# A change to a kernel

A Trainium2 kernel in raw Bass. Each change is traced through the code before it is run; then its result is given, and at the end why.

## The inputs

From the reference program:

~~~python
D_MODEL = 1024
BATCH = 1
SEQ = 1024
DEPTH = 1
DEC_BATCH = 8
DEC_SEQ = 4
PAST_LEN = 1024
PAGE_SIZE = 128
A_HEADS = 8
A_HEAD_DIM = 64
A_ROT_DIM = A_HEAD_DIM // 4
A_PATTERNS = ((128, 1), (512, 4), (2048, 16))
A_MAX_WINDOW = 2048
A_WIDTH = A_HEADS * A_HEAD_DIM
B_HEADS = 8
B_NOPE_DIM = 64
B_ROPE_DIM = 32
B_V_DIM = 64
B_Q_LORA = 384
B_KV_LORA = 256
D_FF = 4 * D_MODEL
PLE_DIM = 256
ROPE_THETA = 500000.0
RMS_EPS = 1e-6
Q_BLOCK = 128
IN_SPLITS = (A_WIDTH, A_WIDTH, A_WIDTH, B_Q_LORA, B_KV_LORA, B_ROPE_DIM, D_MODEL, D_MODEL)
D_IN = sum(IN_SPLITS)
kernel_name = 'hybrid_dilated_mla_decoder_step'
_drawn_inputs = setup_inputs
def setup_inputs(seed: int = 0) -> dict:
    key = jax.random.key(seed)
    ks = jax.random.split(key, 26)
    n_pages = PAST_LEN // PAGE_SIZE
    n_used = DEC_BATCH * n_pages
    n_phys = (5 * n_used + 3) // 4
    wb = min(A_MAX_WINDOW, PAST_LEN)
    f32 = jnp.float32
    def nrm(k, shape, scale=1.0):
        return jax.random.normal(k, shape, f32) * scale
    def gain(k, shape):
        return 1.0 + 0.05 * jax.random.normal(k, shape, f32)
    page_table = jax.random.permutation(ks[6], n_phys)[:n_used].reshape(DEC_BATCH, n_pages).astype(jnp.int32)
    return {
        'x_prompt': nrm(ks[0], (BATCH, SEQ, D_MODEL)),
        'x_sample': nrm(ks[1], (DEC_BATCH, DEC_SEQ, D_MODEL)),
        'cache_win_k': nrm(ks[2], (DEPTH, DEC_BATCH, wb, A_HEADS, A_HEAD_DIM)),
        'cache_win_v': nrm(ks[3], (DEPTH, DEC_BATCH, wb, A_HEADS, A_HEAD_DIM)),
        'cache_ckv': nrm(ks[4], (DEPTH, n_phys, PAGE_SIZE, B_KV_LORA)),
        'cache_kpe': nrm(ks[5], (DEPTH, n_phys, PAGE_SIZE, B_ROPE_DIM)),
        'page_table': page_table,
        'p_prompt': nrm(ks[7], (DEPTH, BATCH, SEQ, PLE_DIM)),
        'p_sample': nrm(ks[8], (DEPTH, DEC_BATCH, DEC_SEQ, PLE_DIM)),
        'g_mix': gain(ks[9], (DEPTH, D_MODEL)),
        'w_in': nrm(ks[10], (DEPTH, D_MODEL, D_IN), D_MODEL ** -0.5),
        'g_q': gain(ks[11], (DEPTH, B_Q_LORA)),
        'w_uq': nrm(ks[12], (DEPTH, B_Q_LORA, B_HEADS * (B_NOPE_DIM + B_ROPE_DIM)), B_Q_LORA ** -0.5),
        'g_kv': gain(ks[13], (DEPTH, B_KV_LORA)),
        'w_uk': nrm(ks[14], (DEPTH, B_KV_LORA, B_HEADS, B_NOPE_DIM), B_KV_LORA ** -0.5),
        'w_uv': nrm(ks[15], (DEPTH, B_KV_LORA, B_HEADS, B_V_DIM), B_KV_LORA ** -0.5),
        'w_oa': nrm(ks[16], (DEPTH, A_WIDTH, D_MODEL), A_WIDTH ** -0.5),
        'w_ob': nrm(ks[17], (DEPTH, B_HEADS * B_V_DIM, D_MODEL), (B_HEADS * B_V_DIM) ** -0.5),
        'w_o': nrm(ks[18], (DEPTH, D_MODEL, D_MODEL), D_MODEL ** -0.5),
        'g_ffn': gain(ks[19], (DEPTH, D_MODEL)),
        'w_up': nrm(ks[20], (DEPTH, D_MODEL, D_FF), D_MODEL ** -0.5),
        'w_down': nrm(ks[21], (DEPTH, D_FF, D_MODEL), D_FF ** -0.5),
        'g_ple': gain(ks[22], (DEPTH, D_MODEL)),
        'w_ple_gate': nrm(ks[23], (DEPTH, D_MODEL, D_MODEL), D_MODEL ** -0.5),
        'w_ple': nrm(ks[24], (DEPTH, PLE_DIM, D_MODEL), PLE_DIM ** -0.5),
        'g_final': gain(ks[25], (D_MODEL,)),
    }
def setup_inputs(seed=0):
    import zlib
    import numpy as np
    out = dict(_drawn_inputs(seed))
    spreads = {}
    factors = {'cache_kpe': 3.624, 'g_q': 8.0, 'g_ple': 22.136}
    for name, (base, spread) in spreads.items():
        noise = np.random.default_rng([zlib.crc32(name.encode()), seed]).standard_normal(out[name].shape)
        drawn = base * np.exp(spread * noise) if base else spread * noise
        out[name] = __import__('jax').numpy.asarray(drawn.astype(out[name].dtype))
    for name, factor in factors.items():
        out[name] = (out[name] * factor).astype(out[name].dtype)
    return out
~~~

## The kernel

This version passes the check below. Parts that the changes do not touch are left out, as marked.

~~~python
import itertools
from contextlib import ExitStack
import numpy as np
import concourse.bass as bass
from concourse import mybir
F32 = mybir.dt.float32
F32R = mybir.dt.float32r
I32 = mybir.dt.int32
ALU = mybir.AluOpType
ACT = mybir.ActivationFunctionType
P = 128
D = 1024
SEQ = 1024
NSEQ, TDEC = 8, 4
NS = NSEQ * TDEC
T = SEQ + NS
NT = SEQ // P + 1
ROWS = [P] * (NT - 1) + [NS]
NCH = 3
CH = T // NCH
KD = D // P
# ... lines 22 to 24 left out
QL, KL, RD = 384, 256, 32
BH = E + RD
FF = 4 * D
# ... lines 28 to 37 left out
FLOOR = -3e38
# ... lines 39 to 41 left out
BYTES = 4
# ... lines 43 to 46 left out
RX = RW + 6 * KD * P * BYTES
RM = RX + KD * T * BYTES
TOP = 229368
R_CQ = (TOP - NT * (QL + KL + RD) * BYTES) // 32 * 32 - 64
class Room:
    def __init__(self, nc, start, end=TOP):
        self.nc, self.next, self.end = nc, start, end
    def __call__(self, name, shape, dt=F32):
        size = -(-int(np.prod(shape[1:])) * BYTES // 32) * 32
        assert self.next + size <= self.end, (name, self.next + size, self.end)
        made = self.nc.alloc_sbuf_tensor_at(name, list(shape), dt, offset=self.next)
        self.next += size
        return made
# ... lines 60 to 107 left out
def build(nc, io):
    with ExitStack() as ctx:
        g = Program(nc, io)
        g.stage_sems = []
        def sem(name):
            g.stage_sems.append(nc.alloc_semaphore(name=name))
            return g.stage_sems[-1]
        g.sem = sem
# ... lines 116 to 123 left out
        room = Room(nc, BASE, R1)
# ... lines 125 to 127 left out
        g.gains = room("gains", [P, 4, KD])
        g.rstd_bc = room("rstd_bc", [P, T])
# ... lines 130 to 134 left out
        g.w_loaded = [ctx.enter_context(nc.semaphore(f"w_loaded{j}")) for j in range(2)]
        g.w_hi, g.w_split, g.full, g.free = (
            ctx.enter_context(nc.semaphore(n)) for n in ("w_hi", "w_split", "full", "free"))
        g.copied = ctx.enter_context(nc.semaphore("copied"))
        g.units = g.chunks = g.turns = 0
        room = Room(nc, R1, R2)
        g.h_hi = room("h_hi", [P, KD, T], F32R)
        g.h_lo = room("h_lo", [P, KD, T], F32R)
        room = Room(nc, R_CQ)
# ... lines 144 to 146 left out
        room = Room(nc, R2)
# ... lines 148 to 158 left out
        room = Room(nc, g.room_b, R_CQ)
# ... lines 160 to 167 left out
        room = Room(nc, R1, R2)
# ... lines 169 to 192 left out
def project_natural(g):
    nc = g.nc
    room = Room(nc, R2, R_CQ)
# ... lines 196 to 198 left out
    w_hi = room("wn_hi", [P, 2, KD, 512], F32R)
# ... lines 200 to 217 left out
    room = Room(nc, room_after_nat, x_nat_end)
# ... lines 219 to 243 left out
    steps = [(b, t) for b in range(5) for t in range(NT)]
# ... lines 245 to 253 left out
    with nc.Block() as block:
# ... lines 255 to 491 left out
        def _(dve):
# ... lines 493 to 498 left out
            for t in range(NT):
                for half in range(2):
# ... lines 501 to 504 left out
                    ks = slice(4 * half, 4 * half + 4)
# ... lines 506 to 566 left out
def multiply_chunk(pe, g, bank, j, c, ks, act_hi, act_lo, signal=1):
    out = g.bank[:, bank, :CH]
    cols = slice(c * CH, (c + 1) * CH)
# ... lines 570 to 583 left out
def columns(w, m):
    return w.rearrange("(k p) c -> p k c", p=P)[:, :, bass.ds(m * P, P)]
def in_pairs(eng, n, body, peel=True):
# ... lines 587 to 596 left out
def project_gates(g):
    nc = g.nc
    room = Room(nc, g.gate_split_at + KD * 512 * BYTES, g.room_kept)
# ... lines 600 to 611 left out
    room = Room(nc, g.gate_stage_at + 2 * KD * P * BYTES, g.gate_split_at)
    ring = [room(f"ws_ring{j}", [P, SK, H * E]) for j in range(2)] + ring
    q_rows = room("ws_q_rows", [P, H // 2, NSEQ, NS])
    room = Room(nc, g.ckv_t_at, g.room_b)
# ... lines 616 to 620 left out
    sem = lambda name: g.sem(f"ws_{name}")
# ... lines 622 to 634 left out
    before = lambda n, odd: len(range(odd, n, 2))
# ... lines 636 to 894 left out
def project_latents(g):
    nc = g.nc
    w_uk, cos_b, sin_b, g_q, l_in = g.w_uk_sb, g.cos_b_sb, g.sin_b_sb, g.g_q_sb, g.l_in
    room = Room(nc, R1, R2)
# ... lines 899 to 916 left out
    with nc.Block() as block:
# ... lines 918 to 924 left out
        def _(pool):
            pool.memset(q_nat[:, :, :].rearrange("p b (a e) -> p b a e", e=QW)[:, :, :, BH:P], 0.0).then_inc(clear, 1)
            for t in range(NT):
# ... lines 928 to 944 left out
                if t < NT - 1:
                    hi, lo, w = ((uk_hi, uk_lo, g.w_uk_sb), (uv_hi, uv_lo, g.w_uv_sb))[t // 4]
                    part = (slice(None), t // 2 % 2, slice(t % 2 * 256, t % 2 * 256 + 256))
# ... lines 948 to 951 left out
        def _(pe):
# ... lines 953 to 971 left out
            def queries(t):
                r = ROWS[t]
                pe.wait_ge(cq_lo_s, t + 1)
                for half in range(2):
# ... lines 976 to 978 left out
                    cols = slice(half * QL, (half + 1) * QL)
# ... lines 980 to 1021 left out
            for n in range(H):
# ... lines 1023 to 1028 left out
                cols, heads = slice(half * 512, (half + 1) * 512), slice(pair * P, (pair + 1) * P)
# ... lines 1030 to 1185 left out
def attend_latent(g, ahead):
    nc = g.nc
    room = Room(nc, g.room_b, ahead.start - SEQ * BYTES)
    sem = lambda name: g.sem(f"l_{name}")
# ... lines 1190 to 1196 left out
    steps = [(pair, i) for pair in range(H // 2) for i in reversed(range(NT - 1))]
# ... lines 1198 to 1208 left out
    taken = lambda side, n: side_of[:n].count(side)
# ... lines 1210 to 1215 left out
    with nc.Block() as block:
# ... lines 1217 to 1269 left out
        def _(dve):
            def largest(s, side):
# ... lines 1272 to 1276 left out
                dve.tensor_tensor_reduce(out=prob[:, side, s % 3, :w],
                                         in0=g.bank[:, 2 * side:2 * side + 2, :].rearrange("p a b -> p (a b)")[:, :w],
                                         in1=mask[:, NT - 2 - i:, :].rearrange("p a b -> p (a b)"),
                                         scale=-1.0, scalar=-FLOOR, op0=ALU.add, op1=ALU.min,
# ... lines 1281 to 1332 left out
        room = Room(nc, R2, RW)
# ... lines 1334 to 1361 left out
def attend_window(g, window):
    nc = g.nc
    sem = lambda name: g.sem(f"w_{name}")
# ... lines 1365 to 1375 left out
    steps = [(pair, i) for pair in range(H // 2) for i in reversed(range(NT - 1))]
# ... lines 1377 to 1540 left out
        room = Room(nc, self.start)
# ... lines 1542 to 1557 left out
        at = s * NPAGE + n
# ... lines 1559 to 1585 left out
def attend_latent_sample(g, ahead, window):
    nc = g.nc
    sem = lambda name: g.sem(f"ls_{name}")
    key_t, rope_t, keys, rope, v_new = ahead.key_t, ahead.rope_t, ahead.keys, ahead.rope, ahead.v_new
    room = Room(nc, R1, R1 + H // 2 * T * BYTES)
# ... lines 1591 to 1596 left out
    room = Room(nc, g.room_b + 3 * (NT - 1) * H * E // 2 * BYTES, ahead.start)
# ... lines 1598 to 1608 left out
    done = lambda n, odd: len(range(odd, n, 2))
# ... lines 1610 to 1871 left out
HALF = T // 2
CW = HALF // 2
NP = FF // (2 * P)
Q = 4 * P
PRODUCTS = ("p1", "p2", "p6", "p5", "p7", "p3", "p4")
DOWN = ("d0", "d1", "d2", "d3")
TOKENS = {"p1": 0, "p7": 1, "p6": 2, "p3": 3, "p5": 4, "p2": 5, "p4": 6}
LAST = NP - 1
# ... lines 1880 to 1891 left out
ORDER = program_of_products()
ENTRY = {key: n for n, key in enumerate(ORDER)}
ENDS = list(itertools.accumulate(6 if name in DOWN else 1 for _, name in ORDER))
DONE = dict(zip(ORDER, ENDS))
ENDS_OF_CHUNKS = 6 * sum(name in DOWN for _, name in ORDER)
CHUNK = dict(zip(ORDER, itertools.accumulate([0] + [6 if name in DOWN else 0 for _, name in ORDER[:-1]])))
# ... lines 1898 to 1918 left out
def takes_until(i, label):
    return sum(len(TAKES[j == 0]) for j in range(i)) + TAKES[i == 0].index(label) + 1
# ... lines 1921 to 1926 left out
class Step:
    def __init__(self, g, kind, w, act, out=None, gain=None, per_unit=3):
        self.kind, self.w, self.act, self.out, self.gain, self.per_unit = kind, w, act, out, gain, per_unit
        self.prev = g.steps[-1] if g.steps else None
        self.unit, self.chunk, self.turn, self.part, self.square = g.units, g.chunks, g.turns, g.parts, 2 * NCH * KD
        g.steps.append(self)
# ... lines 1933 to 1936 left out
def run_tail(g):
    nc = g.nc
    room = Room(nc, RM)
    g.out_w = (g.wu_hi, g.wu_lo)
    g.hg, g.tmp = room("f_hg", [P, 2, CH]), room("f_tmp", [P, 2, CH])
    g.gate_in_sb = room("f_gates", [P, 2, 2, CH])
    g.stat, g.root = room("f_stat", [P, NT]), room("y_root", [P, NT])
    room = Room(nc, R2, RW)
    z = (room("z_hi", [P, KD, T], F32R), room("z_lo", [P, KD, T], F32R))
# ... lines 1946 to 1948 left out
        room = low if n < 4 else high
        g.k_hi.append(room(f"k_hi{n}", [P, 4, HALF], F32R))
        g.k_sum.append(Room(nc, room.next)(f"k_sum{n}", [P, 4, HALF]))
        g.k_lo.append(room(f"k_lo{n}", [P, 4, HALF], F32R))
    g.diag = [Room(nc, high.next)("f_diag0", [P, NT, P]), Room(nc, R2)("f_diag1", [P, NT, P])]
    g.a = [(high("a_hi", [P, 2, T], F32R), high("a_lo", [P, 2, T], F32R))]
    room = Room(nc, R2)
# ... lines 1956 to 1962 stand in the diff
    for n in range(3):
        g.e_hi.append(room(f"e_hi{n}", [P, Q], F32R))
        g.e_sum.append(Room(nc, room.next)(f"e_sum{n}", [P, Q]))
        g.e_lo.append(room(f"e_lo{n}", [P, Q], F32R))
    room = Room(nc, R1, R2)
    h3 = g.h3 = (room("h3_hi", [P, KD, T], F32R), room("h3_lo", [P, KD, T], F32R))
    room = Room(nc, R2 + NT * P * BYTES)
    g.total = room("final_total", [P, T])
    g.sig = room("ple_sig", [P, 2, CH])
    g.ple_tmp = room("ple_tmp", [P, 2, CH])
    room = Room(nc, R2 + 4 * T * BYTES, R2 + 12 * T * BYTES)
    g.wp_hi = room("w_ple_hi", [P, 2, D], F32R)
    g.wp = Room(nc, room.next)("w_ple_sb", [P, 2, D])
    g.wp_lo = room("w_ple_lo", [P, 2, D], F32R)
# ... lines 1977 to 1983 stand in the diff
    g.y = Room(nc, R1, R2)("y_nat", [P, NT, D])
    (g.hg_s, g.hi_s, g.lo_s, g.sq_s, g.acc_s, g.clear_s, g.x_in, g.sum_s, g.stat_s, g.mean_s, g.root_s,
     g.diag_s, g.bc_s, g.bc_got, g.p_in, g.wp_in, g.p_hi_s, g.p_lo_s, g.wp_lo_s, g.sig_s, g.px_s, g.pdone_s, g.y_full) = map(g.sem, (
         "t_hg", "t_hi", "t_lo", "t_sq", "t_acc", "t_clear", "t_x_in", "t_sum", "t_stat", "t_mean", "t_root",
         "t_diag", "t_bc", "t_bc_got", "t_p_in", "t_wp_in", "t_p_hi", "t_p_lo", "t_wp_lo", "t_sig", "t_px", "t_pdone", "t_y_full"))
    (g.k_sum_s, g.k_hi_s, g.k_lo_pool, g.k_lo_dve, g.late_hi_s, g.late_lo_dve, g.late_lo_pool) = map(g.sem, (
# ... lines 1990 to 1997 stand in the diff
    y_out = [g.sem(f"y_out{j}") for j in range(3)]
    g.parts = 0
    g.squares = 3 * NCH * KD
    g.steps = []
    merge = Step(g, "merge", None, (g.o_hi, g.o_lo), z, per_unit=6)
    out = g.out_step = Step(g, "residual", g.w_o[0], z)
    ple = Step(g, "ple", g.w_ple_gate[0], h3, per_unit=6)
    with nc.Block() as block:
        @block.sync
        def _(sp):
            for st in (merge, out):
                def pair(i, st=st):
                    for j in range(2):
                        sp.wait_ge(g.w_split, i * 2 + st.unit + j - 1)
# ... lines 2012 to 2014 left out
                        else:
                            sp.dma_start(g.w_stage[:, j], columns(st.w, i * 2 + j)).then_inc(g.w_loaded[j], 16)
# ... lines 2017 to 2019 left out
                    for k in range(KD - 2, KD):
                        load_residual(sp, g, k)
            load_mlp(sp, g)
            sp.wait_ge(g.m_done, DONE[LAST, "p4"])
# ... lines 2024 to 2031 stand in the diff
                    sp.dma_start(ple_stage[:, j], columns(ple.w, i * 2 + j)).then_inc(g.w_loaded[j], 16)
            for t in range(NT):
                sp.wait_ge(g.y_got[t % 2], t // 2 + 1)
                dst = g.y_prompt[0, t * P:(t + 1) * P, :] if t < NT - 1 else g.y_sample.rearrange("s t d -> (s t) d")
# ... lines 2036 to 2040 left out
        def _(pool):
            def merge_pair(i, st=merge):
                for j in range(2):
                    if not first(i):
                        pool.wait_ge(g.w_loaded[j], (i * 2 + st.turn + 2) * 16)
                        pool.wait_ge(g.full, i * (2 * st.per_unit) + st.chunk - (st.per_unit if j == 0 else 0))
                        split_weights(pool, g, j, i * 2 + st.unit + j + 1)
# ... lines 2048 to 2057 left out
                    elif i:
                        low_of_unit(pool, g, 2 * i - 1)
                    else:
                        low_parts(pool, g, merge, KD // 2 - 1, 1)
            split_mlp(pool, g)
# ... lines 2063 to 2071 stand in the diff
                    pool.wait_ge(g.full, i * (2 * ple.per_unit) + ple.chunk - (ple.per_unit if j == 0 else 0))
                    split_ple(pool, g, ple_stage, ple_split, j, i * 2 + ple.unit + j + 1)
            pool.wait_ge(g.stat_s, 6)
            inverse_root(pool, g, g.root[:, :], g.stat[:, :], 1.0 / D, g.mean_s, 3, g.root_s)
        @block.tensor
        def _(pe):
            for st in (merge, out):
                def pair(i, st=st):
                    for j in range(2):
                        pe.wait_ge(g.w_split, i * 2 + st.unit + j + 1)
                        for n in range(st.per_unit):
                            c, half = (n // 2, n % 2) if st.kind == "merge" else (n, 0)
                            if first(i) and j == 0 and st.prev and half == 0:
                                pe.wait_ge(g.lo_s, st.part - 2 + c)
                            pe.wait_ge(g.free, i * (2 * st.per_unit) + st.chunk + st.per_unit * j + n - 5)
                            ks = [(4 * half + k, 4 * half + k) for k in range(4)] if st.kind == "merge" else [(k, k) for k in range(KD)]
# ... lines 2088 to 2092 left out
                            multiply_chunk(pe, g, (st.per_unit * j + n) % 6, j, c, ks, *st.act, signal=signal)
                in_pairs(pe, KD, pair)
            multiply_mlp(pe, g)
            for m in range(KD):
                embed_unit(pe, g, ple, m)
            write_products(pe, g)
        @block.vector
        def _(dve):
            dve.memset(g.rstd_bc[:, :], 0.0).then_inc(g.clear_s, 1)
# ... lines 2102 to 2104 left out
            dve.wait_ge(g.clear_s, 1)
# ... lines 2106 to 2108 left out
            dve.wait_ge(g.m_done, ENDS[-1])
            dve.memset(g.total[:, :], 0.0).then_inc(g.clear_s, 1)
# ... lines 2111 to 2114 left out
            dve.wait_ge(g.clear_s, 3)
# ... lines 2116 to 2120 left out
        def _(act):
            for q in range(2):
                load_gates(act, g, 0, q)
            def merge_pair(i, last=False):
                for q in range(6):
                    act.wait_ge(g.hg_s, i * 6 + merge.part + q + 1)
                    act.activation(chunk_of(z[0], i, q), g.hg[:, q % 2:q % 2 + 1, :], ACT.Copy).then_inc(g.hi_s, 1)
# ... lines 2128 to 2139 left out
            def ple_pair(i):
                for q in range(6):
                    act.wait_ge(g.free, i * 12 + ple.chunk + 2 * q + 1)
                    act.activation(g.sig[:, q % 2, :], g.ple_tmp[:, q % 2, :], ACT.Sigmoid).then_inc(g.sig_s, 1)
                    act.wait_ge(g.px_s, i * 6 + q + 1)
                    act.wait_ge(g.acc_s, i * 6 + 2 * NCH * KD + q)
# ... lines 2146 to 2184 left out
def late_part(g, n, half):
    ks, cols = slice(2 * half, 2 * half + 2), {5: slice(0, HALF), 6: slice(HALF, T)}[n]
# ... lines 2187 to 2238 left out
        which = ((0, 1) if m < 4 else (2, 3))[n]
# ... lines 2240 to 2320 left out
    n, at = QUAD[i, name]
# ... lines 2322 to 2329 left out
def gain_first(act, g, i, name):
    n, _ = QUAD[i, name]
    wait_raw(act, g, i, name)
    for k in range(4):
        part = g.raw[n][:, k * P:(k + 1) * P]
        at = 4 * (int(name[2]) - 1) + k
        done = act.activation(part, part, ACT.Copy, scale=g.gains[:, 1, at:at + 1])
    done.then_inc(g.gained_first, 1)
def scale_quad(pool, g, i, name):
    n, _ = QUAD[i, name]
    k = 4 * (int(name[2]) - 1)
    raw = g.raw[n][:, :].rearrange("p (k c) -> p k c", k=4)
    wait_raw(pool, g, i, name)
    pool.tensor_tensor(raw, raw, g.gains[:, 1, k:k + 4].unsqueeze(2).to_broadcast([P, 4, P]), ALU.mult).then_inc(g.gained, 1)
def quad_of(g, i, name):
    return g.raw[QUAD[i, name][0]][:, :]
def sum_weights(dve, g, i, name):
    product = g.e_sum[slot_of(i, "p6")][:, :]
    if name == "t1":
        wait_gained(dve, g, i, "w11")
        wait_gained(dve, g, i, "w21")
        if i == 0:
            dve.wait_ge(g.summed, sums_until(0, "t3"))
        out, one, other = quad_of(g, i, "w21"), quad_of(g, i, "w21"), quad_of(g, i, "w11")
    elif name == "t2":
        wait_gained(dve, g, i, "w22")
        dve.wait_ge(g.summed, sums_until(i, "t1"))
        wait_slot(dve, g, i, "p6")
        out, one, other = product, quad_of(g, i, "w22"), quad_of(g, i, "w21")
    elif name == "t3" and i == 0:
        wait_gained(dve, g, i, "w21")
        wait_gained(dve, g, i, "w22")
        dve.wait_ge(g.w_split, g.out_step.unit + KD)
        out, one, other = g.raw[2][:, :], quad_of(g, i, "w22"), quad_of(g, i, "w21")
    elif name == "t3":
        dve.wait_ge(g.summed, sums_until(i, "t2"))
        dve.wait_ge(g.e_ready, ENTRY[i, "p1"] + 1)
        out, one, other = quad_of(g, i, "w11"), product, quad_of(g, i, "w11")
    else:
        wait_gained(dve, g, i, "w12")
        dve.wait_ge(g.summed, sums_until(i, "t2"))
        if i:
            dve.wait_ge(g.e_ready, ENTRY[i, "p2"] + 1)
        out, one, other = g.raw[3][:, :] if i == 0 else quad_of(g, i, "w12"), quad_of(g, i, "w12"), product
    dve.tensor_tensor(out, one, other, ALU.subtract).then_inc(g.summed, 1)
def source_of(g, i, name):
    if name in DOWN:
# ... lines 2377 to 2381 left out
    return quad_of(g, i, {"p1": "w11", "p2": "w12", "p5": "w21", "p7": "w11", "p3": "w22", "p4": "w12"}[name])
def high_entry(act, g, i, name):
    if name in DOWN:
        wait_raw(act, g, i, name)
    elif name in ("p1", "p2", "p3"):
        wait_gained(act, g, i, {"p1": "w11", "p2": "w12", "p3": "w22"}[name])
    else:
        act.wait_ge(g.summed, sums_until(i, {"p5": "t1", "p6": "t2", "p7": "t3", "p4": "t4"}[name]))
    if name != "p6":
        wait_slot(act, g, i, name)
    act.activation(g.e_hi[slot_of(i, name)][:, :], source_of(g, i, name), ACT.Copy).then_inc(g.e_hi_s, 1)
def low_entry(pool, g, i, name):
    s = slot_of(i, name)
    pool.wait_ge(g.e_hi_s, ENTRY[i, name] + 1)
    if name == "p6":
        pool.wait_ge(g.summed, sums_until(i, "t4"))
    pool.tensor_tensor(g.e_lo[s][:, :], source_of(g, i, name), g.e_hi[s][:, :].bitcast(F32), ALU.subtract).then_inc(g.e_ready, 1)
def split_mlp(pool, g):
    for n in range(7):
        low_entry(pool, g, *ORDER[n])
        if ORDER[n][1] == "p4":
            pool.wait_ge(g.stat_s, 2)
            inverse_root(pool, g, g.stat[:, :], g.stat[:, :], 1.0 / D, g.mean_s, 1, g.root_s)
# ... lines 2405 to 2414 stand in the diff
            scale_quad(pool, g, i + 1, "w11")
        low_entry(pool, g, i, "p6")
        if i < LAST:
            scale_quad(pool, g, i + 1, "w12")
        for name in PRODUCTS[3:]:
# ... lines 2420 to 2445 stand in the diff
    pool.wait_ge(g.ple_gained, n - g.steps[-1].unit)
    pool.tensor_tensor(split[:, j, 0], stage[:, j], one, ALU.mult).then_inc(g.w_hi, 1)
    pool.wait_ge(g.w_hi, n - KD)
    pool.tensor_tensor(split[:, j, 1], stage[:, j], split[:, j, 0].bitcast(F32), ALU.subtract).then_inc(g.w_split, 1)
def multiply_product(pe, g, i, name):
# ... lines 2451 to 2453 left out
    pe.wait_ge(g.e_ready, ENTRY[i, name] + 1)
    for c in range(2):
        out, cols = g.bank[:, bank + c, :CW], slice(c * CW, (c + 1) * CW)
        for k in range(4):
            a, b = g.k_hi[n][:, k, cols], g.k_lo[n][:, k, cols]
# ... lines 2459 to 2461 left out
    last.then_inc(g.m_done, 1)
def multiply_down(pe, g, i, name):
    s, first_chunk = slot_of(i, name), CHUNK[i, name]
    w, v = (x[s][:, :].rearrange("p (k c) -> p k c", k=2) for x in (g.e_hi, g.e_lo))
    a_hi, a_lo = g.a[1 if i == NP else 0]
    pe.wait_ge(g.e_ready, ENTRY[i, name] + 1)
    if name == "d0":
        pe.wait_ge(g.a_lo_s, 4 * i)
    for q in range(6):
        n = first_chunk + q
        unit, c = slice(q // 3 * P, (q // 3 + 1) * P), q % 3
        if q == -first_chunk % 4 and (name == "d0" and i <= LAST or (i, name) == (LAST, "d1")):
            done = LAST if name == "d1" else i - 1
            pe.wait_ge(g.taken, takes_until(done, "c21+z" if done else "c11+p2"))
        if n >= 4:
            pe.wait_ge(g.x_added, n - 3)
        out, cols = g.bank[:, 4 + n % 4, :CH], slice(c * CH, (c + 1) * CH)
        for k in range(2):
            pe.matmul(out, w[:, k, unit], a_hi[:, k, cols], start=k == 0, stop=False)
            pe.matmul(out, w[:, k, unit], a_lo[:, k, cols], start=False, stop=False)
            last = pe.matmul(out, v[:, k, unit], a_hi[:, k, cols], start=False, stop=k == 1)
        last.then_inc(g.m_done, 1)
def multiply_mlp(pe, g):
    st = g.out_step
    for i, name in ORDER:
# ... lines 2487 to 2489 left out
        if i == 0:
# ... lines 2491 to 2499 left out
            elif name == "p3":
                pe.wait_ge(g.free, st.chunk + NCH * KD)
                pe.wait_ge(g.acc_s, NCH * KD)
# ... lines 2503 to 2507 left out
            elif name == "p4":
                pe.wait_ge(g.taken, takes_until(0, "c21+p3"))
                spread_products(pe, g, 0, 3, CW, takes_until(0, "c22+p7"))
                pe.wait_ge(g.taken, takes_until(0, "c22+x"))
# ... lines 2512 to 2515 left out
        elif name == "p1":
            if i == 1:
                pe.wait_ge(g.bc_got, 3)
            pe.wait_ge(g.taken, takes_until(i - 1, "c22+p7" if i == 1 else "c11+p2"))
# ... lines 2520 to 2523 left out
        elif name == "p5":
            chunks = 24 * i if i < LAST else 24 * (LAST - 1) + 6
            pe.wait_ge(g.x_added, max(n + 1 for n in range(chunks - 4, chunks) if n % 4 < 2))
# ... lines 2527 to 2530 left out
        elif name == "p4":
            pe.wait_ge(g.taken, takes_until(i, "c22+x"))
# ... lines 2533 to 2537 left out
def take(dve, g, i, label):
    at, name = takes_until(i, label), label[:3]
# ... lines 2540 to 2542 left out
    if label[3] == "f":
        if i > 0 and name == "c12":
            dve.wait_ge(g.m_done, DONE[i, "p4"])
            dve.wait_ge(g.a_lo_s, quads_until(i - 1, name))
            dve.scalar_tensor_tensor(halved(c), halves_of(g, bank_of(i, "p4")), 0.0, halved(rstd), ALU.max, ALU.mult).then_inc(g.taken, 1)
            return
        dve.wait_ge(g.taken, at - 1)
        if i == 0:
            dve.wait_ge(g.bc_got, 3)
        dve.scalar_tensor_tensor(c, c, 0.0, rstd, ALU.max, ALU.mult).then_inc(g.taken, 1)
        return
    product = {"x": {"c12": "p4", "c22": "p6" if i == 0 else "p7"}.get(name), "z": "p3"}.get(label[4:], label[4:])
    dve.wait_ge(g.m_done, DONE[i, product])
    dve.wait_ge(g.copied_c, copies_until(i, name))
    dve.wait_ge(g.taken, at - 1)
    dve.tensor_tensor(halved(c), halved(c), halves_of(g, bank_of(i, product)), ALU.add).then_inc(g.taken, 1)
def place_of(g, i, name, part):
    mh, th = int(name[1]) - 1, int(name[2]) - 1
    return g.a[1 if i == LAST else 0][part][:, mh, th * HALF:(th + 1) * HALF]
def low_quad(dve, g, i, name):
    dve.wait_ge(g.a_hi_s, quads_until(i, name))
    dve.tensor_tensor(place_of(g, i, name, 1), g.c[name][:, :], place_of(g, i, name, 0).bitcast(F32), ALU.subtract).then_inc(g.a_lo_s, 1)
def add_down(dve, g, i, name, qs=range(6)):
    for q in qs:
        n = CHUNK[i, name] + q
        m, c = 2 * int(name[1]) + q // 3, q % 3
        x = g.x[:, m, c * CH:(c + 1) * CH]
        dve.wait_ge(g.m_done, DONE[i, name] - 5 + q)
        dve.tensor_tensor(x, g.bank[:, 4 + n % 4, :CH], x, ALU.add).then_inc(g.x_added, 1)
def accumulate_mlp(dve, g):
    low_of_last(dve, g, 2)
    add_square(dve, g, g.rstd_bc, NCH - 1, NCH * KD)
    low_of_last(dve, g, 3)
    low_of_both(dve, g, 1)
    sum_weights(dve, g, 0, "t4")
# ... lines 2578 to 2589 left out
    for label in ("c12+x", "c12f"):
        take(dve, g, 0, label)
    low_quad(dve, g, 0, "c21")
    for label in ("c11+p2", "c11f"):
        take(dve, g, 0, label)
# ... lines 2595 to 2600 stand in the diff
            add_down(dve, g, i, "d0")
# ... lines 2602 to 2618 stand in the diff
            low_quad(dve, g, i, "c11")
        low_quad(dve, g, i, "c22")
        take(dve, g, i, "c21+z")
# ... lines 2622 to 2651 stand in the diff
    if i:
        act.wait_ge(g.a_lo_s, quads_until(i - 1, name))
    else:
        act.wait_ge(g.late_lo_dve, C_NAMES.index(name) + 1)
    act.activation(halved(g.c[name][:, :]), halves_of(g, bank_of(i, product)), ACT.Copy).then_inc(g.copied_c, 1)
def square_quad(act, g, i, name):
    act.wait_ge(g.taken, takes_until(i, name + "f"))
    act.activation(g.c[name][:, :], g.c[name][:, :], ACT.Square).then_inc(g.a_sq, 1)
def high_quad(act, g, i, name):
    act.wait_ge(g.a_sq, quads_until(i, name))
    if i:
        act.wait_ge(g.m_done, DONE[(i, "p5") if i == LAST else (i, "d3")])
    act.activation(place_of(g, i, name, 0), g.c[name][:, :], ACT.Copy).then_inc(g.a_hi_s, 1)
def round_mlp(act, g):
# ... lines 2666 to 2682 left out
    high_entry(act, g, 0, "p2")
# ... lines 2684 to 2696 left out
    for i in range(1, NP):
        copy_c(act, g, i, "c11")
        if i < LAST:
            high_entry(act, g, i, "d1")
            high_entry(act, g, i, "d2")
# ... lines 2702 to 2705 left out
        if i < LAST:
            for name in ("d3", "p6", "p5"):
                high_entry(act, g, i, name)
        high_entry(act, g, i, "p7")
        if i < LAST:
# ... lines 2711 to 2715 left out
        if i == LAST:
            high_quad(act, g, i, "c11")
        high_entry(act, g, *((i + 1, "p1") if i < LAST else (LAST, "d1")))
        square_quad(act, g, i, "c22")
        high_quad(act, g, i, "c22")
        high_entry(act, g, *((i + 1, "p2") if i < LAST else (NP, "d0")))
        square_quad(act, g, i, "c21")
        high_quad(act, g, i, "c21")
        high_entry(act, g, *((i + 1, "d0") if i < LAST else (LAST, "d2")))
        square_quad(act, g, i, "c12")
        high_quad(act, g, i, "c12")
    act.wait_ge(g.wp_in, 16)
    act.activation(g.wp_hi[:, :, :], g.wp[:, :, :], ACT.Copy).then_inc(g.p_hi_s, 1)
# ... lines 2729 to 2747 stand in the diff
        r = ROWS[t]
        eng.wait_ge(g.y_full, t + 1)
        out, src = g.y[:r, t, :], g.bank[:r, 2 * (t % 3):2 * (t % 3) + 2, :].rearrange("p a b -> p (a b)")
        if odd:
            eng.tensor_scalar(out, src, g.root[:r, t:t + 1], None, ALU.mult).then_inc(g.y_got[odd], 1)
        else:
            eng.activation(out, src, ACT.Copy, scale=g.root[:r, t:t + 1]).then_inc(g.y_got[odd], 1)
def load_merge_unit(sp, g, m, j):
    for half, w in enumerate((g.w_oa, g.w_ob)):
        sp.dma_start(g.w_stage[:, j, 4 * half:4 * half + 4, :], columns(w[0], m)).then_inc(g.w_loaded[j], 16)
def load_residual(sp, g, k):
    part = (slice(None), bass.ds(k, 1), slice(None))
    sp.dma_start(g.x[part], g.xt_d[part]).then_inc(g.x_in, 16)
def chunk_of(x, i, q):
    c = q % 3
    return x[:, bass.ds(i * 2 + q // 3, 1), c * CH:(c + 1) * CH]
def split_weights(pool, g, j, n):
    one = g.ones[:, 0:1].unsqueeze(2).to_broadcast([P, KD, P])
    pool.tensor_tensor(g.wu_hi[:, j], g.w_stage[:, j], one, ALU.mult).then_inc(g.w_hi, 1)
    pool.wait_ge(g.w_hi, n)
    pool.tensor_tensor(g.wu_lo[:, j], g.w_stage[:, j], g.wu_hi[:, j].bitcast(F32), ALU.subtract).then_inc(g.w_split, 1)
def low_parts(pool, g, st, i, j):
    if not st.out:
        return
    for c in range(NCH):
        q = 3 * j + c
        pool.wait_ge(g.hi_s, i * 6 + st.part + q + 1)
        pool.tensor_tensor(chunk_of(st.out[1], i, q), g.hg[:, q % 2:q % 2 + 1, :], chunk_of(st.out[0], i, q).bitcast(F32),
                           ALU.subtract).then_inc(g.lo_s, 1)
def load_gates(act, g, i, q, free=None):
# ... lines 2778 to 2780 left out
    src = g.gate_d.rearrange("a k p t -> k p a t")[bass.ds(i * 2 + q // 3, 1), :, :, c * CH:(c + 1) * CH]
    act.dma_start(g.gate_in_sb[:, q % 2], src.rearrange("k p a t -> p (k a) t")).then_inc(g.gates_in[q % 2], 16)
def take_merge(dve, g, st, i):
    for q in range(6):
        dve.wait_ge(g.gates_in[q % 2], (i * 3 + q // 2 + 1) * 16)
        for half in range(2):
# ... lines 2787 to 2790 left out
            dve.tensor_tensor(g.tmp[:, half, :], g.bank[:, n % 6, :CH], g.gate_in_sb[:, q % 2, half, :], ALU.mult).then_inc(g.free, 1)
        dve.wait_ge(g.free, i * 12 + st.chunk + 2 * q + 2)
        if not (first(i) and q < 2):
            dve.wait_ge(g.lo_s, i * 6 + st.part + q - 1)
        dve.tensor_tensor(g.hg[:, q % 2, :], g.tmp[:, 0, :], g.tmp[:, 1, :], ALU.add).then_inc(g.hg_s, 1)
def take_embedding(dve, g, st, i):
    for q in range(6):
# ... lines 2798 to 2801 left out
        dve.tensor_tensor(g.ple_tmp[:, q % 2, :], g.bank[:, 2 * c, :CH], g.rstd_bc[:, c * CH:(c + 1) * CH], ALU.mult).then_inc(g.free, 1)
        dve.wait_ge(g.full, i * 12 + st.chunk + embedding + 1)
        dve.wait_ge(g.sig_s, i * 6 + q + 1)
        dve.tensor_tensor(g.ple_hg[:, q % 2, :], g.bank[:, 2 * c + 1, :CH], g.sig[:, q % 2, :], ALU.mult).then_inc(g.free, 1)
        dve.wait_ge(g.free, i * 12 + st.chunk + 2 * q + 2)
        dve.tensor_tensor(x, x, g.ple_hg[:, q % 2:q % 2 + 1, :], ALU.add).then_inc(g.px_s, 1)
        add_square(dve, g, g.total, c, i * 6 + st.square + q + 1)
        dve.tensor_scalar(x, x, g.gains[:, 3, bass.ds(i * 2 + q // 3, 1)], None, ALU.mult).then_inc(g.pdone_s, 1)
def add_square(dve, g, total, c, at):
    dve.wait_ge(g.sq_s, at)
    cols = slice(c * CH, (c + 1) * CH)
    dve.tensor_tensor(total[:, cols], total[:, cols], g.sq[:, :], ALU.add).then_inc(g.acc_s, 1)
# ... lines 2814 to 2820 stand in the diff
        for k in ks:
            w, v = g.ple_w[:, m % 2, 0, k], g.ple_w[:, m % 2, 1, k]
            a, b = (x[:, k, cols] for x in st.act)
            pe.matmul(out, w, a, start=k == 0, stop=False)
            pe.matmul(out, w, b, start=False, stop=False)
            last = pe.matmul(out, v, a, start=False, stop=k == KD - 1)
        if ks[-1] == KD - 1:
            last.then_inc(g.full, 1)
    def embedding(c):
        if m:
            pe.wait_ge(g.free, st.chunk + 6 * m + 2 * c - 4)
        elif c == 2:
            pe.wait_ge(g.x_added, ENDS_OF_CHUNKS - 2)
        out = g.bank[:, 2 * c + 1, :CH]
        for k in range(2):
            w, v = g.wp_hi[:, k, m * P:(m + 1) * P], g.wp_lo[:, k, m * P:(m + 1) * P]
            a, b = g.p_hi[:, k, c * CH:(c + 1) * CH], g.p_lo[:, k, c * CH:(c + 1) * CH]
# ... lines 2838 to 2841 left out
    if m == 0:
        pe.wait_ge(g.wp_lo_s, 1)
# ... lines 2844 to 2846 left out
        pe.wait_ge(g.w_split, st.unit + 1)
        for c in range(NCH):
            if c == 2:
                pe.wait_ge(g.x_added, ENDS_OF_CHUNKS)
            gate(c, range(6))
        pe.wait_ge(g.acc_s, 2 * NCH * KD)
        sum_features(pe, g, g.rstd_bc, 7)
# ... lines 2854 to 2856 left out
    else:
        pe.wait_ge(g.w_split, st.unit + m + 1)
# ... lines 2859 to 2861 left out
def spread_products(pe, g, n, bank, at, taken=None):
# ... lines 2863 to 2867 left out
    if taken is not None:
        pe.wait_ge(g.taken, taken)
# ... lines 2870 to 2884 left out
def take_factors(dve, g, n, third, at):
    for b, (bank, first_col, a, z) in enumerate(((6, 0, 0, 512), (7, 0, 512, 1024), (third, at, 1024, T))):
        dve.wait_ge(g.bc_s, 3 * n + b + 1)
        dve.tensor_copy(g.rstd_bc[:, a:z], g.bank[:, bank, first_col:first_col + z - a]).then_inc(g.bc_got, 1)
# ... lines 2889 to 2951 left out
~~~

## The check

Each version is built for the chip and then run in the instruction-level simulator with its race detector on. The run must end, and the outputs must be finite and agree with the reference within bounds. A version can fail by a data race, a semaphore race, a deadlock, NaN or inf, wrong values, a read of memory that it has not written, or a refusal by the build. The simulator fills memory that was never written with NaN and refuses most reads of bytes that still belong to an earlier tile.

## Change 1, to the kernel above

~~~diff
--- before.py
+++ after.py
@@ -1956,7 +1956,7 @@
     g.a.append((room("a2_hi", [P, 2, T], F32R), room("a2_lo", [P, 2, T], F32R)))
     room = Room(nc, RM)
     g.c = {name: room(name, [P, HALF]) for name in C_NAMES}
-    g.sq2 = room("h3_square", [P, 2, CH])
+    g.squares_of = Room(nc, RM + KD * P * BYTES)("h3_squares", [P, T])
     room = Room(nc, RW, RX)
     g.raw = [room(f"raw{n}", [P, Q]) for n in range(6)]
     g.e_hi, g.e_lo, g.e_sum = [], [], []
@@ -1977,7 +1977,7 @@
     g.p_hi = room("p_hi", [P, 2, T], F32R)
     g.p_t = Room(nc, room.next)("p_t_sb", [P, 2, T])
     g.p_lo = room("p_lo", [P, 2, T], F32R)
-    ple_stage = Room(nc, RM)("w_stage_ple", [P, 2, KD, P])
+    ple_stage = g.ple_stage = Room(nc, RM)("w_stage_ple", [P, 2, KD, P])
     g.ple_hg = Room(nc, RM + 4 * HALF * BYTES)("ple_hg", [P, 2, CH])
     ple_split = g.ple_w = Room(nc, RW, RX)("wu_ple", [P, 2, 3, KD, P], F32R)
     g.x = Room(nc, RX, RM)("x_res", [P, KD, T])
@@ -1990,8 +1990,8 @@
         "k_sum", "k_hi", "k_lo_pool", "k_lo_dve", "k_late_hi", "k_late_lo_dve", "k_late_lo_pool"))
     (g.m_done, g.summed, g.e_hi_s, g.e_ready, g.gained, g.gained_first, g.copied_c, g.taken, g.out_hi) = map(g.sem, (
         "m_done", "m_summed", "m_e_hi", "m_e_ready", "m_gained", "m_gained_first", "m_copied_c", "m_taken", "out_w_hi"))
-    (g.a_sq, g.a_hi_s, g.a_lo_s, g.x_added, g.h3_hi_s, g.h3_lo_s, g.ple_gained) = map(g.sem, (
-        "m_a_sq", "m_a_hi", "m_a_lo", "m_x_added", "h3_hi_s", "h3_lo_s", "t_ple_gained"))
+    (g.a_sq, g.a_hi_s, g.a_lo_s, g.x_added, g.h3_hi_s, g.h3_lo_s, g.h3_lo_last, g.ple_gained) = map(g.sem, (
+        "m_a_sq", "m_a_hi", "m_a_lo", "m_x_added", "h3_hi_s", "h3_lo_s", "h3_lo_last", "t_ple_gained"))
     g.raw_in = [g.sem(f"m_raw_in{n}") for n in range(6)]
     g.y_got = [g.sem(f"t_y_got{odd}") for odd in range(2)]
     g.gates_in = [g.sem(f"t_gates_in{j}") for j in range(2)]
@@ -2024,8 +2024,9 @@
             sp.dma_start(g.wp[:, :, :], g.w_ple[0].rearrange("(k p) c -> p k c", p=P)).then_inc(g.wp_in, 16)
             sp.dma_start(g.p_t[:, :, :], g.p_t_d).then_inc(g.p_in, 16)
             sp.wait_ge(g.a_lo_s, 4 * NP)
-            for j in range(2):
-                sp.dma_start(ple_stage[:, j], columns(ple.w, j)).then_inc(g.w_loaded[j], 16)
+            sp.dma_start(ple_stage[:, 0], columns(ple.w, 0)).then_inc(g.w_loaded[0], 16)
+            sp.wait_ge(g.acc_s, 2 * NCH * KD)
+            sp.dma_start(ple_stage[:, 1], columns(ple.w, 1)).then_inc(g.w_loaded[1], 16)
             with sp.Fori(1, KD // 2) as i:
                 for j in range(2):
                     sp.wait_ge(g.w_split, i * 2 + ple.unit + j - 1)
@@ -2063,9 +2064,7 @@
             split_last(pool, g, ple_stage, ple_split, ple.unit)
             pool.wait_ge(g.stat_s, 4)
             inverse_root(pool, g, g.stat[:, :], g.stat[:, :], 1.0 / D, g.mean_s, 2, g.root_s)
-            pool.wait_ge(g.w_loaded[1], (ple.turn + 1) * 16)
-            pool.wait_ge(g.m_done, ENDS[-1])
-            split_ple(pool, g, ple_stage, ple_split, 1, ple.unit + 2)
+            low_of_gate(pool, g, 1)
             with pool.Fori(1, KD // 2) as i:
                 for j in range(2):
                     pool.wait_ge(g.w_loaded[j], (i + ple.turn + 1) * 16)
@@ -2405,10 +2404,16 @@
             for half in range(2):
                 low_late(pool, g, 5, half, g.late_lo_pool)
     for i in range(1, NP):
-        for name in PRODUCTS[:2] + DOWN[:1]:
-            low_entry(pool, g, i, name)
-        scale_quad(pool, g, i, "w21")
-        scale_quad(pool, g, i, "w22")
+        low_entry(pool, g, i, "p1")
+        if i == LAST:
+            scale_quad(pool, g, i, "w21")
+        low_entry(pool, g, i, "p2")
+        if i == LAST:
+            scale_quad(pool, g, i, "w22")
+        low_entry(pool, g, i, "d0")
+        if i < LAST:
+            scale_quad(pool, g, i, "w21")
+            scale_quad(pool, g, i, "w22")
         if i < LAST:
             for name in DOWN[1:]:
                 low_entry(pool, g, i, name)
@@ -2420,26 +2425,19 @@
             low_entry(pool, g, i, name)
 def split_last(pool, g, stage, split, at):
     low_entry(pool, g, LAST, "d1")
+    pool.wait_ge(g.taken, takes_until(LAST, "c12f"))
+    pool.memset(g.rstd_bc[:, :], 0.0).then_inc(g.clear_s, 1)
     low_entry(pool, g, NP, "d0")
-    pool.wait_ge(g.p_hi_s, 1)
-    for n in range(8):
-        part = (slice(None), n // 4, slice(n % 4 * 256, n % 4 * 256 + 256))
-        done = pool.tensor_tensor(g.wp_lo[part], g.wp[part], g.wp_hi[part].bitcast(F32), ALU.subtract)
-    done.then_inc(g.wp_lo_s, 1)
     low_entry(pool, g, LAST, "d2")
     low_entry(pool, g, NP, "d1")
-    for n in range(NCH * KD):
-        if n == 6:
+    for m in range(KD - 1):
+        if m == 2:
             low_entry(pool, g, LAST, "d3")
             low_entry(pool, g, NP, "d2")
-        if n == 12:
+        if m == 4:
             low_entry(pool, g, NP, "d3")
-            pool.wait_ge(g.w_loaded[0], (g.steps[-1].turn + 1) * 16)
-            split_ple(pool, g, stage, split, 0, at + 1)
-        m, c = divmod(n, NCH)
-        cols = slice(c * CH, (c + 1) * CH)
-        pool.wait_ge(g.h3_hi_s, n + 1)
-        pool.tensor_tensor(g.h3[1][:, m, cols], g.x[:, m, cols], g.h3[0][:, m, cols].bitcast(F32), ALU.subtract).then_inc(g.h3_lo_s, 1)
+            low_of_gate(pool, g, 0)
+        low_of_unit_input(pool, g, m, g.h3_lo_s)
 def split_ple(pool, g, stage, split, j, n):
     one = g.ones[:, 0:1].unsqueeze(2).to_broadcast([P, KD, P])
     pool.tensor_tensor(stage[:, j], stage[:, j], g.gains[:, 2, :].unsqueeze(2).to_broadcast([P, KD, P]), ALU.mult).then_inc(g.ple_gained, 1)
@@ -2595,6 +2593,9 @@
     low_quad(dve, g, 0, "c12")
     low_quad(dve, g, 0, "c11")
     for i in range(1, NP):
+        if i == LAST:
+            for name in ("t1", "t2", "t3", "t4"):
+                sum_weights(dve, g, i, name)
         take(dve, g, i, "c11+p2")
         take(dve, g, i, "c11f")
         if i < LAST:
@@ -2602,17 +2603,13 @@
             sum_weights(dve, g, i, "t1")
             add_down(dve, g, i, "d1")
             add_down(dve, g, i, "d2", (0,))
-        else:
-            add_down(dve, g, i, "d0", (0, 1))
-            sum_weights(dve, g, i, "t1")
-        for name in ("t2", "t3", "t4"):
-            sum_weights(dve, g, i, name)
-        if i < LAST:
+            for name in ("t2", "t3", "t4"):
+                sum_weights(dve, g, i, name)
             add_down(dve, g, i, "d2", range(1, 6))
             add_down(dve, g, i, "d3")
             low_quad(dve, g, i, "c11")
         else:
-            add_down(dve, g, i, "d0", range(2, 6))
+            add_down(dve, g, i, "d0")
         take(dve, g, i, "c22+x")
         take(dve, g, i, "c22f")
         if i == LAST:
@@ -2622,30 +2619,35 @@
         take(dve, g, i, "c21f")
         take(dve, g, i, "c12f")
         low_quad(dve, g, i, "c21")
+        if i == LAST:
+            add_down(dve, g, LAST, "d1", (0, 1))
         low_quad(dve, g, i, "c12")
-    dve.memset(g.rstd_bc[:, :], 0.0).then_inc(g.clear_s, 1)
     dve.memset(g.stat[:, :], float(D)).then_inc(g.stat_s, 1)
-    add_down(dve, g, LAST, "d1")
+    add_down(dve, g, LAST, "d1", range(2, 6))
     dve.wait_ge(g.clear_s, 2)
-    for n in range(NCH * KD):
-        if n == 6:
-            add_last_square(dve, g, n - 1)
+    for m in range(KD):
+        name = f"d{m // 2}"
+        if m == 2:
+            dve.wait_ge(g.p_hi_s, 1)
+            dve.tensor_tensor(g.wp_lo[:, :, :], g.wp[:, :, :], g.wp_hi[:, :, :].bitcast(F32), ALU.subtract).then_inc(g.wp_lo_s, 1)
+            add_down(dve, g, LAST, "d2")
             dve.wait_ge(g.p_hi_s, 2)
             dve.tensor_tensor(g.p_lo[:, :, :], g.p_t[:, :, :], g.p_hi[:, :, :].bitcast(F32), ALU.subtract).then_inc(g.p_lo_s, 1)
-            add_down(dve, g, LAST, "d2")
-        if n == 12:
-            add_last_square(dve, g, n - 1)
+        if m == 4:
             add_down(dve, g, LAST, "d3")
-        add_down(dve, g, NP, f"d{n // 6}", (n % 6,))
-        if n not in (0, 6, 12):
-            add_last_square(dve, g, n - 1)
-    add_last_square(dve, g, NCH * KD - 1)
-def add_last_square(dve, g, n):
-    cols = slice(n % 3 * CH, (n % 3 + 1) * CH)
-    dve.wait_ge(g.sq_s, NCH * KD + n + 1)
-    if n >= 3:
-        dve.wait_ge(g.acc_s, NCH * KD + n - 2)
-    dve.tensor_tensor(g.rstd_bc[:, cols], g.rstd_bc[:, cols], g.sq2[:, n % 2, :], ALU.add).then_inc(g.acc_s, 1)
+        add_down(dve, g, NP, name, range(m % 2 * 3, m % 2 * 3 + 3))
+        if m:
+            add_last_squares(dve, g, m - 1)
+    low_of_unit_input(dve, g, KD - 1, g.h3_lo_last)
+    add_last_squares(dve, g, KD - 1)
+def add_last_squares(dve, g, m):
+    dve.wait_ge(g.sq_s, NCH * (KD + m + 1))
+    if m:
+        dve.wait_ge(g.acc_s, NCH * (KD + m))
+    dve.tensor_tensor(g.rstd_bc[:, :], g.rstd_bc[:, :], g.squares_of[:, :], ALU.add).then_inc(g.acc_s, NCH)
+def low_of_unit_input(eng, g, m, done):
+    eng.wait_ge(g.h3_hi_s, m + 1)
+    eng.tensor_tensor(g.h3[1][:, m, :], g.x[:, m, :], g.h3[0][:, m, :].bitcast(F32), ALU.subtract).then_inc(done, 1)
 def copy_c(act, g, i, name):
     product = {"c11": "p1", "c12": "p7", "c21": "p6", "c22": "p5"}[name]
     act.wait_ge(g.m_done, DONE[i, product])
@@ -2729,19 +2731,32 @@
     act.wait_ge(g.p_in, 16)
     act.activation(g.p_hi[:, :, :], g.p_t[:, :, :], ACT.Copy).then_inc(g.p_hi_s, 1)
     high_entry(act, g, NP, "d1")
-    for n in range(NCH * KD):
-        if n == 6:
+    for m in range(KD):
+        if m == 2:
             high_entry(act, g, LAST, "d3")
             high_entry(act, g, NP, "d2")
-        if n == 12:
+        if m == 4:
             high_entry(act, g, NP, "d3")
-        m, c = divmod(n, NCH)
-        x = g.x[:, m, c * CH:(c + 1) * CH]
-        act.wait_ge(g.x_added, CHUNK[NP, f"d{n // 6}"] + n % 6 + 1)
-        act.activation(g.h3[0][:, m, c * CH:(c + 1) * CH], x, ACT.Copy).then_inc(g.h3_hi_s, 1)
-        if n >= 2:
-            act.wait_ge(g.acc_s, NCH * KD + n - 1)
-        act.activation(g.sq2[:, n % 2, :], x, ACT.Square).then_inc(g.sq_s, 1)
+            act.wait_ge(g.e_ready, ENTRY[LAST, "d3"] + 1)
+            high_of_gate(act, g, 0)
+        act.wait_ge(g.x_added, CHUNK[NP, f"d{m // 2}"] + m % 2 * 3 + 3)
+        act.activation(g.h3[0][:, m, :], g.x[:, m, :], ACT.Copy).then_inc(g.h3_hi_s, 1)
+        if m:
+            act.wait_ge(g.acc_s, NCH * (KD + m))
+        act.activation(g.squares_of[:, :], g.x[:, m, :], ACT.Square).then_inc(g.sq_s, NCH)
+    act.wait_ge(g.m_done, ENDS[-1])
+    high_of_gate(act, g, 1)
+def high_of_gate(act, g, m):
+    act.wait_ge(g.w_loaded[m], (g.steps[-1].turn + 1) * 16)
+    for k in range(KD):
+        part = g.ple_stage[:, m, k, :]
+        done = act.activation(part, part, ACT.Copy, scale=g.gains[:, 2, k:k + 1])
+    done.then_inc(g.ple_gained, 1)
+    act.wait_ge(g.ple_gained, m + 1)
+    act.activation(g.ple_w[:, m, 0], g.ple_stage[:, m], ACT.Copy).then_inc(g.w_hi, 1)
+def low_of_gate(pool, g, m):
+    pool.wait_ge(g.w_hi, g.steps[-1].unit + m + 1 - KD)
+    pool.tensor_tensor(g.ple_w[:, m, 1], g.ple_stage[:, m], g.ple_w[:, m, 0].bitcast(F32), ALU.subtract).then_inc(g.w_split, 1)
 def take_y(g, eng, odd):
     eng.wait_ge(g.root_s, 3)
     for t in range(odd, NT, 2):
@@ -2814,7 +2829,7 @@
 def embed_unit(pe, g, st, m):
     def gate(c, ks=range(KD)):
         if m == 0:
-            pe.wait_ge(g.h3_lo_s, NCH * ks[-1] + c + 1)
+            pe.wait_ge(*((g.h3_lo_last, 1) if ks[-1] == KD - 1 else (g.h3_lo_s, ks[-1] + 1)))
         if ks[0] == 0:
             pe.wait_ge(g.free, st.chunk + 6 * m + 2 * c - 5)
         out, cols = g.bank[:, 2 * c, :CH], slice(c * CH, (c + 1) * CH)
~~~

### Trace

Step 1. The diff, in order.
- `g.sq2` becomes `g.squares_of`, [P, T] at RM + KD*P*4.
- `ple_stage` is also stored as `g.ple_stage`.
- A semaphore `h3_lo_last` is new.
- sync: stage half 1 loads only after `acc_s` reaches 2*NCH*KD.
- Pool: gate 1 becomes `low_of_gate(pool, g, 1)`; the waits on `w_loaded[1]` and `m_done` leave Pool.
- `split_mlp`: in LAST the w21 and w22 scalings move before d0.
- `split_last`: Pool clears `rstd_bc`, drops `wp_lo`, and makes the low part of h3 for units 0 to 6.
- Vector: the sums of LAST move to its front; two d1 adds come earlier; it takes over `wp_lo`, unit 7 of h3 low, and whole-row square sums.
- Scalar: whole-unit copies and squares, plus `high_of_gate`.
- PE: `gate` waits on new counts.

Step 2. Bytes. HALF = 528, so a c quad is 2112 B and four of them fill RM to RM+8448. `squares_of` is 4224 B at RM+4096 to RM+8320. `ple_stage` half 0 is RM to RM+4096 and half 1 is RM+4096 to RM+8192. `ple_hg` starts at RM+8448. So `squares_of` shares bytes with c quads and with stage half 1.
The first Square waits for `x_added` of NP d0. That add waits `m_done`, and PE's d0 for i = NP waits `a_lo_s` 4*NP, so every c read is over. Half 1 is loaded after `acc_s` 48, when the last square sum has completed. Both overlaps are ordered.

Step 3. The square counts. `acc_s` and `sq_s` stand at 24 before the loop. At m = 0 Square brings `sq_s` to 27 and the sum waits `NCH * (KD + m + 1)` = 27, then raises `acc_s` to 27. At m = 1 Square waits `acc_s` 27; at m = 4, 36; at m = 7, 45, and the final sum gives 48. Later waits at 2*NCH*KD still mean 48. An increment of NCH is new; the Trainium skill says that compute semaphores can go up by 1 and does not say that 3 is refused here.

Step 4. Does the Pool clear of `rstd_bc` race? It waits `takes_until(LAST, "c12f")`; c12f is the last printed take that reads `rstd`. Vector waits `clear_s` 2 before it sums into the buffer. Increment 1 precedes the takes, 2 follows them, and 3 follows Vector's wait on 2, so no wait can be met by another increment. p4's low part is taken before `split_last`, and Vector's d1 adds come after c12f, so this wait closes no cycle.

Step 5. The sums at the front of LAST. t1 needs w21, which Pool scales after p1. t2 waits for p6's slot; with entries p1, p2, d0, p6 over three slots (`slot_of` not printed) that would be p1's product, whose printed wait is on an earlier take. t3 waits e_ready of p1, and t4 waits that of p2 and needs w22's path, which Pool reaches before d0. PE's d0 stalls at its fifth chunk until Vector adds the first, and Vector gets there once p2 is done. No cycle appears in the printed lines; `load_mlp` is left out.

Step 6. Down order on Vector: LAST d1, NP d0 (m = 0, 1), LAST d2, NP d1 (2, 3), LAST d3, NP d2 (4, 5), NP d3 (6, 7). Scalar's wait is `CHUNK[NP, f"d{m // 2}"] + m % 2 * 3 + 3`: at m = 0 that is the third chunk of d0, at m = 7 the sixth of d3. The counts agree with the order in which Pool feeds entries.

Step 7. Gate 0. `ple_w` half 0 is 12288 B at RW, the same bytes as the six 2048 B raw tiles. High part 0 covers raw0 and raw1; the low part covers raw2 and raw3. Scalar waits only `ENTRY[LAST, "d3"] + 1`, while Pool still reads raw tiles for NP d2 and NP d3. Whether those lie in raw0 or raw1 depends on `QUAD`, which is left out, so this stays open. The low part follows `low_entry(NP, "d3")` on Pool and waits `w_hi`, which Scalar raises after that same `ENTRY[LAST, "d3"] + 1` wait, so it is ordered after the raw reads up to that entry; for NP d2 and NP d3 it too depends on `QUAD`. Gate 1 writes the e tiles after `m_done` ENDS[-1].

Step 8. Gate counts. Scalar brings `ple_gained` to 1, then 2; Pool's first later unit waits `n - unit` = 3 after its own increment. Pool's `w_hi` waits are unit + 1 - KD and unit + 2 - KD, the values of the removed calls. Scale operands are [P, 1] SBUF pointers, legal for an ACTIVATE.

Step 9. `wp_lo` on Vector waits `p_hi_s` 1, subtracts in place and signals `wp_lo_s`, which PE awaits with `pe.wait_ge(g.wp_lo_s, 1)`. That closes it.

Step 10. The low part of h3 has two producers. Pool runs `for m in range(KD - 1)`, so units 0 to 6 raise `h3_lo_s` to 7. Vector does unit 7 and raises `h3_lo_last` to 1. PE's wait is `(g.h3_lo_last, 1) if ks[-1] == KD - 1 else (g.h3_lo_s, ks[-1] + 1)`. For `gate(c, range(6))` it is `h3_lo_s` 6, covering units 0 to 5. For a call whose ks ends in 7, the wait is only on Vector's unit 7. Who then orders unit 6?

Step 11. Following unit 6. Vector's unit 7 waits `h3_hi_s` 8, raised by Scalar. Scalar's copies of units 6 and 7 do not wait for Pool's low part. The added `pe.wait_ge(g.acc_s, 2 * NCH * KD)` rests on Scalar's squares and Vector's sums. `w_split` unit + 1 comes from Pool at m = 4, before unit 6. The Trainium skill's overview says that engines run in parallel and synchronise only through semaphores, so none of these orders Pool's write of `g.h3[1][:, 6, :]` before PE's `b` read of it. The removed wait, `NCH * ks[-1] + c + 1`, was on one Pool counter and did cover unit 6.

Step 12. Is there a separate call for unit 6 alone? The calls after `sum_features` are left out. `gate(c, range(6))` leaves 6 and 7, and a call with ks (6, 7) would carry the gap. Two calls, (6,) then (7,), would wait 7 and be safe. A `spread_products` placed before them could also order unit 6 through Pool's `inverse_root`, which follows `split_last`. The printed lines give neither. No printed wait names `h3_lo_s` 7 except through such a call.

Step 13. Weighing. Squares, clears, sums and gate counts close. The raw-tile overlap in step 7 is open but unseen. The strongest finding is PE reading the low part of unit 6 under a semaphore that only Vector's unit 7 raises. The bytes will normally have been written by then, so values may come out right, but the detector would report a read that nothing orders after Pool's write. The forecast is a data race on h3_lo unit 6; a pass would need the unseen calls to split 6 from 7 or to follow Pool's root.

Verdict before the run: it fails with a data race (chance of passing: 36 in 100).

### Result

The version failed with a data race.

~~~text
RaceCondition: Single-core race (core 0)
READ(h3_lo_12617) without proper synchronization with prior op WRITE(h3_lo_12617) which is Pool instruction #518, but this READ is only synchronized with Pool instructions through #517.
Prior Instruction I-13730 :  PL TensorTensor wait:S[h3_hi_s]>=7 out=[dt.float32r@h3_lo_12617_set+6336:[[8448, 128], [1, 1056]]] in=[dt.float32@x_res_12630_set+6336:[[8448, 128], [1, 1056]], dt.float32@h3_hi_12616_set+6336:[[8448, 128], [1, 1056]]] op=AluOpType.subtract  update:S[h3_lo_s]++1
Current Instruction I-20266 :  PE Matmult out=[dt.float32@bank_set:[[4096, 128], [1, 352]]] in=[dt.float32r@h3_lo_12617_set+6336:[[8448, 128], [1, 352]], dt.float32r@wu_ple_12629_set+768:[[6144, 128], [1, 128]]] start_tensor_calc=False stop_tensor_calc=False tile_size=(128, 128) tile_position=(0, 0) 
~~~

## Trying a fix

Steps 10 and 11 found this. Offset 6336 is 6 * 1056, so Pool instruction #518 writes unit 6 of `h3_lo`, and PE's read has synchronised only through #517. A call ending in unit 7 needs `h3_lo_s` at `KD - 1` as well as `h3_lo_last`.

~~~diff
--- before.py
+++ after.py
@@ -2830,5 +2830,7 @@
     def gate(c, ks=range(KD)):
         if m == 0:
-            pe.wait_ge(*((g.h3_lo_last, 1) if ks[-1] == KD - 1 else (g.h3_lo_s, ks[-1] + 1)))
+            pe.wait_ge(g.h3_lo_s, min(ks[-1] + 1, KD - 1))
+            if ks[-1] == KD - 1:
+                pe.wait_ge(g.h3_lo_last, 1)
         if ks[0] == 0:
             pe.wait_ge(g.free, st.chunk + 6 * m + 2 * c - 5)
~~~

Both producers are now awaited: Pool's seven increments cover units 0 to 6, and Vector's one covers unit 7. `h3_lo_s` never exceeds 7, so `min` prevents an impossible wait for 8. Pool writes unit 6 before its wait on `stat_s` 4 and needs only earlier PE products, so no cycle should form. The remaining risk is a later fault in the gate loads or square counts, which read as ordered. Chance of passing: 84 in 100.

The patched version passed the check.

The run confirms that waiting on both counters removes the reported race and forms no deadlock in the check; the patched version was not run on a chip. The patch cures the fault. A call that ends at k = 7 waits for exactly the two producers of the low part, and `gate(c, range(6))` still waits `h3_lo_s` 6. No part of the change is given up.

## Why change 1 failed

The rule, that engines are ordered only through semaphores, is from the Trainium skill's overview. Before the change one Pool counter protected these lines: for k = 7 the wait `NCH * ks[-1] + c + 1` asked for at least 22, past the 21 increments of units 0 to 6. A chip has the same hazard: PE could read stale bytes.

The trace in hindsight. Steps 10 and 11 decided it. One detail of step 11 is false: it calls `pe.wait_ge(g.acc_s, 2 * NCH * KD)` added, but that line stands in the kernel before the change, and the diff adds a wait at that count only on sync. The finding does not rest on it, because that wait says nothing about Pool's unit 6 in either version. The recounted figures hold: 4224 B for `squares_of`, 48 for `acc_s`, 12288 B for half 0 of `ple_w`.

Step 12 left open whether the unprinted calls split k = 6 from k = 7 or follow Pool's root; the message shows that neither ordered unit 6. Step 7's doubt about the raw tiles, and step 3's about an increment of 3, stand in the patched version unchanged, and its pass settles them for the check only. Step 5 rested on unprinted `slot_of` and `load_mlp`; the pass shows no deadlock there.

To carry over. When one of several parts moves to another engine with its own semaphore, check that a consumer of all the parts is ordered after both producers, by a wait on each counter or by another chain of waits, since the old single count covered them all.
